# A change to a kernel

A Trainium2 kernel in raw Bass. Each change is traced through the code before it is run; then its result is given, and at the end why.

## The inputs

From the reference program:

~~~python
D_MODEL = 1024
BATCH = 1
SEQ = 1024
DEPTH = 2
DEC_BATCH = 8
DEC_SEQ = 4
PAST_LEN = 4096
PAGE_SIZE = 128
N_HEADS = 8
HEAD_DIM = 64
N_KV_HEADS = 2
GROUP = N_HEADS // N_KV_HEADS
ATTN_W = N_HEADS * HEAD_DIM
KV_W = N_KV_HEADS * HEAD_DIM
CONV_W = D_MODEL - ATTN_W
CONV_K = 3
WINDOW = 128
BLOCK = 128
W_BUF = min(WINDOW, PAST_LEN)
ROPE_THETA = 10000.0
PLE_DIM = 256
EPS = 1e-6
SCALE = HEAD_DIM ** -0.5
NEG = -1e30
IN_W = 2 * ATTN_W + 2 * KV_W + 4 * CONV_W
SPLITS = (ATTN_W, ATTN_W + KV_W, ATTN_W + 2 * KV_W, 2 * ATTN_W + 2 * KV_W,
          2 * ATTN_W + 2 * KV_W + CONV_W, 2 * ATTN_W + 2 * KV_W + 2 * CONV_W,
          2 * ATTN_W + 2 * KV_W + 3 * CONV_W)
kernel_name = "hymba_swa_sink_shortconv_ple_step"
_drawn_inputs = setup_inputs
def setup_inputs(seed: int = 0) -> dict:
    key = jax.random.key(seed)
    ks = jax.random.split(key, 18)
    f32 = jnp.float32
    n = lambda k, s, sc: jax.random.normal(k, s, f32) * sc
    return {
        "x_prompt": n(ks[0], (BATCH, SEQ, D_MODEL), 1.0),
        "x_sample": n(ks[1], (DEC_BATCH, DEC_SEQ, D_MODEL), 1.0),
        "cache_k": n(ks[2], (DEPTH, DEC_BATCH, W_BUF, N_KV_HEADS, HEAD_DIM), 1.0),
        "cache_v": n(ks[3], (DEPTH, DEC_BATCH, W_BUF, N_KV_HEADS, HEAD_DIM), 1.0),
        "state_conv": n(ks[4], (DEPTH, DEC_BATCH, CONV_K - 1, CONV_W), 1.0),
        "p_prompt": n(ks[5], (DEPTH, BATCH, SEQ, PLE_DIM), 1.0),
        "p_sample": n(ks[6], (DEPTH, DEC_BATCH, DEC_SEQ, PLE_DIM), 1.0),
        "g_norm": 1.0 + n(ks[7], (DEPTH, D_MODEL), 0.05),
        "w_in": n(ks[8], (DEPTH, D_MODEL, IN_W), D_MODEL ** -0.5),
        "sinks": n(ks[9], (DEPTH, N_HEADS), 0.5),
        "conv_w": n(ks[10], (DEPTH, CONV_K, CONV_W), CONV_K ** -0.5),
        "w_out": n(ks[11], (DEPTH, D_MODEL, D_MODEL), D_MODEL ** -0.5),
        "w_pg": n(ks[12], (DEPTH, D_MODEL, D_MODEL), D_MODEL ** -0.5),
        "w_pp": n(ks[13], (DEPTH, PLE_DIM, D_MODEL), PLE_DIM ** -0.5),
        "g_final": 1.0 + n(ks[14], (D_MODEL,), 0.05),
    }
def setup_inputs(seed=0):
    import zlib
    import numpy as np
    out = dict(_drawn_inputs(seed))
    spreads = {}
    factors = {'sinks': 8.0}
    for name, (base, spread) in spreads.items():
        noise = np.random.default_rng([zlib.crc32(name.encode()), seed]).standard_normal(out[name].shape)
        drawn = base * np.exp(spread * noise) if base else spread * noise
        out[name] = __import__('jax').numpy.asarray(drawn.astype(out[name].dtype))
    for name, factor in factors.items():
        out[name] = (out[name] * factor).astype(out[name].dtype)
    return out
~~~

## The kernel

This version passes the check below. Parts that the changes do not touch are left out, as marked.

~~~python
from contextlib import ExitStack
import concourse.bass as bass
from concourse import mybir
F32 = mybir.dt.float32
F32R = mybir.dt.float32r
U32 = mybir.dt.uint32
ALU = mybir.AluOpType
ACT = mybir.ActivationFunctionType
AX = mybir.AxisListType
P = 128
NEG = -1e30
EPS = 1e-6
def hybrid_trunk(nc, x_prompt, x_sample, cache_k, cache_v, state_conv, p_prompt, p_sample, g_norm, w_in,
                 sinks, conv_w, w_out, w_pg, w_pp, g_final, rope_cos, rope_sin, decode_mask,
                 y_prompt, y_sample, new_k_prompt, new_v_prompt, new_conv_prompt,
                 new_k_sample, new_v_sample, new_conv_sample):
    DEPTH, D = g_norm.shape
    SEQ = x_prompt.shape[1]
    DB, DS, _ = x_sample.shape
    NS = DB * DS
    T = SEQ + NS
    KT = D // P
    NCH = 3
    CH = T // NCH
    NB = SEQ // P
    PLE = p_prompt.shape[3]
    KP = PLE // P
    HD = cache_k.shape[4]
    H = sinks.shape[1]
    G = H // 2
    WB = cache_k.shape[2]
    CW = conv_w.shape[2]
    SCALE = float(HD) ** -0.5
    AW = H * HD
    LASTB = T - P
    assert T == NCH * CH and CH <= 512 and KT == 8 and HD == 64 and WB == P and G == 4 and CW == 4 * P
    C_Q, C_K, C_V = 0, AW, AW + P
    C_GA = AW + 2 * P
    C_BG, C_CG, C_HC, C_GC = (C_GA + AW + i * CW for i in range(4))
    A_TILES = [("k", 0, C_K)] + [("q", t, C_Q) for t in range(4)] + [("v", 0, C_V)]
# ... lines 41 to 43 left out
    NA = len(A_TILES)
    A_SLOTS, B_SLOTS = NCH * NA, NCH * KT
    GROUPS = A_SLOTS + B_SLOTS + 2 * B_SLOTS
    FT = NA + 2 * KT
    BCAST, KC_TURN, SC_TURN, QPACK, V_TURN = (3, 2), 7, 8, 17, 19
    D0, AT0 = 20, 26
    TAILS = 70
    NU = 2 * NB + 2
    P_LOADS, P_TURNS = (1, 4, 6), (2, 4, 6)
    def start_of(u):
        return AT0 + 12 * u // 5
    def at_slot(slot, **after):
        return [u for u in range(2 * NB) for d in after.values() if start_of(u) + d == slot]
    def decode_at(slot, d):
        return [g for g in range(2) if D0 + 3 * g + d == slot]
    def count(l, u):
        return l * NU + 2 + u
    def owned(l, c):
        return l * (2 * NB + 1) + 1 + 2 * min(NB, -(-(c + 1) * CH // P))
    def loads_of(w):
        f = w % FT
        if f < NA:
            return 2 if A_TILES[f][0] in ("q", "ga") else 1
        return 3 if f < NA + KT else 2
    def loaded_count(w):
        return 16 * sum(loads_of(i) for i in range(w % 2, w + 1, 2))
    def last_group(w):
        l, f = divmod(w, FT)
        if f < NA + KT:
            return l * GROUPS + NCH * f + NCH - 1
        return l * GROUPS + A_SLOTS + B_SLOTS + 2 * (NCH * (f - NA - KT) + NCH) - 1
    def uses(bank, g):
        return (g + 3 - bank) // 4
    def gates(l, kind, j, c):
        return l * B_SLOTS + (0 if kind == "gc" else 4 * NCH) + NCH * j + c + 1
    def exps(l, u):
        return l * (10 * NB + 4) + 4 + 5 * (u + 1)
    NSQ = B_SLOTS - NCH
    NTAIL = 5 + 2 * DS
    CONSTS = 16 * (1 + DEPTH * 4)
    with ExitStack() as ctx:
        at = [nc.sbuf_base + (-nc.sbuf_base) % 32]
        def place(name, shape, dtype, offset=None):
            n = 4
            for s in shape[1:]:
                n *= s
            if offset is None:
                offset = at[0]
                at[0] += n + (-n) % 32
            return nc.alloc_sbuf_tensor_at(name, shape, dtype, offset=offset), offset
        act, raw, rot, qps, vsa, kcT, vc, pw = [], [], [], [], [], [], [], []
        for i in range(2):
# ... lines 96 to 101 left out
            vsa.append(place(f"vsa{i}", [P, NB // 2, 2, 2, HD], F32R, lo + 4 * T)[0])
            kcT.append(place(f"kcT{i}", [P, DB, P], F32, lo + 4 * T + 4096)[0])
            vc.append(place(f"vc{i}", [P, DB, P], F32, lo + 4 * T + 8192)[0])
            pw.append(place(f"pw{i}", [P, 2, 8, P], F32R, lo + 4 * T + 4096)[0])
            if i == 0:
                xfin, _ = place("xfin", [P, KT, T], F32, off)
            else:
                xnat, _ = place("xnat", [P, NB + 1, D], F32, off)
        stage, _ = place("stage", [P, 2, KT + KP, P], F32)
        ws, _ = place("ws", [P, 2, 2, KT + KP, P], F32R)
        kT, off = place("kT", [P, T], F32)
        vsb, _ = place("vsb", [P, NB // 2, 2, 2, HD], F32R)
        vsmp, _ = place("vsmp", [P, P], F32)
        cosT, cos_at = place("cosT", [P, T], F32)
        sinT, _ = place("sinT", [P, T], F32)
        qst, _ = place("qst", [P, 2, G, P], F32R, cos_at)
        kst, _ = place("kst", [P, 2, 2, 2 * P], F32R, cos_at + 2 * G * P * 4)
        pT, _ = place("pT", [P, 2, KP, T], F32R, off)
        rb, _ = place("rb", [P, T], F32)
        up, off = place("up", [P, 2 + SEQ], F32)
        vraw, _ = place("vraw", [P, T], F32, off)
        us, _ = place("us", [P, DB, 2 + DS], F32)
        acc, _ = place("acc", [P, T], F32, off)
        yc, off = place("yc", [P, (NB + 1) * P], F32)
        diag, _ = place("diag", [P, NB + 1, P], F32, off)
        tmp, _ = place("tmp", [P, 2, CH], F32)
        gate, _ = place("gate", [P, 2, CH], F32)
        comb, _ = place("comb", [P, 4, P], F32)
        ptcp, _ = place("ptcp", [P, 2, 4 * P], F32)
        prev_mask, _ = place("prev_mask", [P, P], F32)
        vlast, _ = place("vlast", [P, P], F32)
        ident, _ = place("ident", [P, P], F32)
        ones, _ = place("ones", [P, P], F32)
        dmask, _ = place("dmask", [P, P + NS + G], F32)
        scT, _ = place("scT", [P, 4, 2 * DB], F32)
        utail, _ = place("utail", [P, 4, 2 + NS], F32)
        gT, _ = place("gT", [P, DEPTH + 1, KT], F32)
        cwT, _ = place("cwT", [P, DEPTH, 3, 4], F32)
        sink, _ = place("sink", [P, DEPTH, H], F32)
        sinkd, _ = place("sinkd", [P, DEPTH, 2], F32)
        nsink, _ = place("nsink", [P, DEPTH, H + 2], F32)
        st, _ = place("st", [P, 8, 4], F32)
        nr, _ = place("nr", [P, 7, NB + 1], F32)
        neg, _ = place("neg", [P, 1], F32)
# ... lines 146 to 149 left out
        def v_of(m, b, g):
            half = vsa[m] if b < NB // 2 else vsb
            return half[:, b % (NB // 2), g, :, :].rearrange("p h d -> p (h d)")
        ytmp = yc[:, 0:T].rearrange("p (c n) -> p c n", c=NCH)
        pn = ptcp[:].rearrange("p a n -> p (a n)").rearrange("p (b n) -> p b n", b=4)
        def psum(name, shape):
            return ctx.enter_context(nc.psum_tensor(name, shape, F32))
        ring = psum("ring", [P, 4, 512])
        aux = psum("aux", [P, 4, 512])
        pS = aux[:, 0:2, :].rearrange("p a n -> p (a n)")
        pT1 = aux[:, 2, :]
        pO = aux[:, 3, :]
        x_turns = [aux[:, 0:2, :], aux[:, 2:4, :], ring[:, 2:4, :]]
        y_turns = [pS] + [ring[:, i:i + 2, :].rearrange("p a n -> p (a n)") for i in (0, 2)]
        PARTS = ((0, 5), (5, NB + 1))
        REST = 2 * (NB + 1)
        Y_OF = ((0, 3, 5, 7), (1, 2, 4, 6, 8))
        def y_stored(b):
            e = 0 if b in Y_OF[0] else 1
            return y_ready[e], Y_OF[e].index(b) + 1
        pS4 = pS.rearrange("p (h n) -> p h n", h=4)
        names = """const_made g_in consts_in x_turned x_hi x_sq x_lo
            loaded0 loaded1 w_scaled w_hi w_lo w_used group_done free0 free1 free2 free3
# ... lines 173 to 179 left out
        S = {n: ctx.enter_context(nc.semaphore(n)) for n in names}
        const_made, consts_in = S["const_made"], S["consts_in"]
        loaded = [S["loaded0"], S["loaded1"]]
        free = [S[f"free{i}"] for i in range(4)]
        y_ready = [S["y_ready0"], S["y_ready1"]]
        x_in = [ctx.enter_context(nc.semaphore(f"x_in{b}")) for b in range(NB + 1)]
        group_done, w_hi, w_lo, w_used, w_scaled = (S[n] for n in ("group_done", "w_hi", "w_lo", "w_used", "w_scaled"))
        def cols(c):
            return slice(c * CH, (c + 1) * CH)
        def xblock(b):
            return (b * P, P) if b < NB else (SEQ, NS)
        block = ctx.enter_context(nc.Block())
        @block.sync
        def _(sp):
            for l in range(DEPTH):
                for f in range(FT):
                    w = l * FT + f
                    s = w % 2
                    if w == 1:
                        for b in range(0, NB, 2):
                            sp.dma_start(xnat[:, b, :], x_prompt[0, b * P:(b + 1) * P, :]).then_inc(x_in[b], 16)
                        sp.dma_start(xnat[P - NS:P, NB, :], x_sample.rearrange("b s d -> (b s) d")).then_inc(x_in[NB], 16)
                    if w >= 2:
                        sp.wait_ge(w_lo, w - 1)
# ... lines 204 to 238 left out
                    if f == (1 if l else 2):
                        if l == 0:
                            sp.wait_ge(S["x_turned"], NB + 1)
                        else:
                            sp.wait_ge(group_done, l * GROUPS)
                            sp.wait_ge(S["tail_out"], 16 * NTAIL * l)
                        mx = 1 - l % 2
# ... lines 246 to 265 left out
                        else:
                            sp.dma_start(pn[0:NS, 0, :], p_sample[l].rearrange("b s n -> (b s) n"))\
                              .then_inc(S["p_in"], 16)
            for b in range(NB + 1):
                sp.wait_ge(*y_stored(b))
                if b < NB:
                    sp.dma_start(y_prompt[0, b * P:(b + 1) * P, :], xnat[:, b, :]).then_inc(S["y_out"], 16)
                else:
                    sp.dma_start(y_sample.rearrange("b s d -> (b s) d"), xnat[P - NS:P, b, :]).then_inc(S["y_out"], 16)
            sp.wait_ge(S["y_out"], 16 * (NB + 1))
            sp.wait_ge(S["cache_out"], 16 * 2 * DEPTH)
            sp.wait_ge(S["tail_out"], 16 * NTAIL * DEPTH)
        @block.gpsimd
        def _(pool):
            pool.memset(ident[:], 0.0).then_inc(S["pool_step"], 1)
            pool.memset(prev_mask[:], 1.0).then_inc(S["pool_step"], 1)
            pool.wait_ge(S["pool_step"], 2)
            pool.affine_select(out=ident[:], in_=ident[:], compare_op=ALU.not_equal, fill=1.0, base=0,
                               pattern=[[-1, P]], channel_multiplier=1).then_inc(const_made, 1)
            pool.affine_select(out=prev_mask[:], in_=prev_mask[:], compare_op=ALU.is_gt, fill=0.0, base=0,
                               pattern=[[1, P]], channel_multiplier=-1).then_inc(const_made, 1)
            pool.memset(ones[:], 1.0).then_inc(const_made, 1)
            pool.memset(neg[:], NEG).then_inc(const_made, 1)
            pool.memset(nr[:, 6, NB:NB + 1], 1.0).then_inc(const_made, 1)
            pool.wait_ge(S["g_in"], 16)
            def mask(l, u):
                n = l * (2 * NB - 2) + u - 2
                halves = pw[1 - l % 2]
                pool.wait_ge(S["pl_done"], l * 2 * NB + u + 1)
                pool.affine_select(out=halves[:, 0], in_=halves[:, 1], compare_op=ALU.is_ge, fill=0.0, base=0,
                                   pattern=[[0, 8], [1, P]], channel_multiplier=-1).then_inc(S["masked"], 1)
                pool.wait_ge(S["masked"], 2 * n + 1)
                pool.affine_select(out=halves[:, 1], in_=halves[:, 1], compare_op=ALU.is_gt, fill=0.0, base=0,
                                   pattern=[[0, 8], [-1, P]], channel_multiplier=1).then_inc(S["masked"], 1)
            def masks(l, f, parts):
                for part in parts:
                    for u in at_slot(NCH * (f - 2) + part, split=5):
                        if u >= 2:
                            mask(l, u)
            for l in range(DEPTH):
                for f in range(FT):
                    w = l * FT + f
                    s, n = w % 2, KT if f < NA + KT else KT + KP
                    pool.wait_ge(loaded[s], loaded_count(w))
                    if f < NA:
                        for k in range(0, n, 2):
                            part = stage[:, s, k:k + 2, :]
                            scaled = nc.gpsimd.tensor_tensor(part, part, gT[:, l, k:k + 2].rearrange("p (k a) -> p k a", a=1)
                                                             .to_broadcast([P, 2, P]), ALU.mult)
                        scaled.then_inc(w_scaled, 1)
                    masks(l, f, (1, 2, 3))
                    pool.wait_ge(w_hi, w + 1)
                    for k in range(0, n, 2):
                        rest = nc.gpsimd.tensor_tensor(ws[:, s, 1, k:k + 2, :], stage[:, s, k:k + 2, :],
                                                       ws[:, s, 0, k:k + 2, :].bitcast(F32), ALU.subtract)
                    rest.then_inc(w_lo, 1)
        @block.tensor
        def _(pe):
            def group(g, w, x, tiles, cs, waits=None, last=None):
                out = ring[:, g % 4, 0:CH]
                if g >= 4:
                    pe.wait_ge(free[g % 4], g // 4)
                n = len(tiles)
                for i, (kw, kx) in enumerate(tiles):
                    if waits:
                        pe.wait_ge(*waits(i))
                    for wp, xp in ((0, 0), (0, 1), (1, 0)):
                        mm = nc.tensor.matmul(out, ws[:, w % 2, wp, kw, :], x[:, xp, kx, cs],
                                              start=(i == 0 and wp == 0 and xp == 0), stop=(i == n - 1 and wp == 1))
                mm.then_inc(group_done, 1)
            def scores(l, u):
                b, g = u // 2, u % 2
                n = l * 2 * NB + u + 1
                pe.wait_ge(S["scores_taken"], count(l, u))
                pe.wait_ge(S["qk_hi"], 3 * n)
                pe.wait_ge(S["qk_lo"], 3 * n)
                keys = slice(0, P if b == 0 else 2 * P)
                for t in range(G):
                    for part in range(2):
                        mm = nc.tensor.matmul(pS4[:, t, keys], qst[:, g, t, :], kst[:, g, part, keys],
                                              start=(part == 0), stop=(part == 1))
                mm.then_inc(S["scores_done"], 1)
            def turn(l, u):
                pe.wait_ge(S["probs_ready"], count(l, u) + 1)
                pe.wait_ge(S["pl_done"], l * 2 * NB + u)
                for t in range(4):
                    mm = nc.tensor.transpose(pT1[:, t * P:(t + 1) * P], combs[u % 2][:, t, :], ident[:])
                mm.then_inc(S["p_turned"], 1)
# ... lines 354 to 367 left out
            def decode_cache(l, g):
                rows = slice(g * HD, (g + 1) * HD)
                mx = 1 - l % 2
                pe.wait_ge(S["q_packed"], l + 1)
                pe.wait_ge(S["kc_taken"], l + 1)
                pe.wait_ge(S["v_taken"], 2 * (l + 1))
                pe.wait_ge(S["v_lo"], 2 * (l + 1))
                pe.wait_ge(S["scores_taken"], l * NU + g)
                for i in range(DB):
                    mm = nc.tensor.matmul(pS[:, i * G * DS:(i + 1) * G * DS], kcT[mx][rows, i, :],
                                          qps[mx][rows, i, :, :].rearrange("p a b -> p (a b)"), start=True, stop=True)
                mm.then_inc(S["dcache_done"], 1)
            def decode_scores(l, g):
                rows = slice(g * HD, (g + 1) * HD)
                pe.wait_ge(S["dcache_taken"], 2 * l + g + 1)
                nc.tensor.transpose(pS[:, 512:512 + P], skt, ident[:])
                mm = nc.tensor.matmul(pS[:, 512 + P:512 + P + NS], qps[1 - l % 2][rows].rearrange("p a b c -> p (a b c)"),
                                      kT[rows, SEQ:T], start=True, stop=True)
                mm.then_inc(S["scores_done"], 1)
            def decode_turn(l, g):
                pe.wait_ge(S["probs_ready"], l * NU + g + 1)
                pe.wait_ge(S["pt_taken"], 4 * l + 2 * g)
                pe.wait_ge(S["pl_done"], l * 2 * NB)
                flat = comb[:].rearrange("p a n -> p (a n)")
                nc.tensor.transpose(pT1[:, 0:P], flat[:, 0:P], ident[:])
                mm = nc.tensor.transpose(pT1[0:NS, P:2 * P], flat[:, P:P + NS], ident[:])
                mm.then_inc(S["p_turned"], 1)
# ... lines 395 to 401 left out
                                 skip_group_check=True)
                for i in range(DB):
                    r = slice(i * G * DS, (i + 1) * G * DS)
                    mm = nc.tensor.matmul(pO[rows, r], vc[1 - l % 2][:, i, rows], ptcp[:, 0, r], start=False,
                                          stop=(i == DB - 1), skip_group_check=True)
                mm.then_inc(S["pv_done"], 1)
            def norm_sums(acc_ready, more=False):
                pe.wait_ge(S["acc_done"], acc_ready)
                for b in range(NB + 1):
                    t0 = b * P if b < NB else LASTB
                    mm = nc.tensor.matmul(pT1[:, b:b + 1], acc[:, t0:t0 + P], ones[:, 0:1], start=True, stop=True)
                if not more:
                    mm.then_inc(S["ss_done"], 1)
            def last_sums(part):
                pe.wait_ge(S["sq_out"], DEPTH * B_SLOTS - 1 + part)
                for b in range(*PARTS[part]):
                    t0 = b * P if b < NB else LASTB
                    mm = nc.tensor.matmul(pT1[:, REST + b:REST + b + 1], yc[:, t0:t0 + P], ones[:, 0:1], start=True,
                                          stop=True)
                mm.then_inc(S["ss_done"], 1)
            def broadcast(l):
                pe.wait_ge(S["diag_done"], l + 1)
                for b in range(NB):
                    mm = nc.tensor.matmul(pS[:, b * P:(b + 1) * P], ones[:], diag[:, b, :], start=True, stop=True)
                    if b == 3:
                        mm.then_inc(S["bcast_done"], 1)
                mm = nc.tensor.matmul(pO[:, 0:P], ones[:], diag[:, NB, :], start=True, stop=True)
                mm.then_inc(S["bcast_done"], 1)
            def turn_x(b):
                n = xblock(b)[1]
                pe.wait_ge(x_in[b], 16)
                if b >= 3:
                    pe.wait_ge(S["x_lo"], b - 2)
                for k in range(KT):
                    mm = nc.tensor.transpose(x_turns[b % 3][:, k // 4, (k % 4) * P:(k % 4) * P + n],
                                             xnat[P - n:P, b, k * P:(k + 1) * P], ident[P - n:P, P - n:P])
                mm.then_inc(S["x_turned"], 1)
            pe.wait_ge(const_made, 5)
            for l in range(DEPTH):
# ... lines 441 to 443 left out
                for f in range(NA):
                    w = l * FT + f
                    for c in range(NCH):
# ... lines 447 to 451 left out
                        pe.wait_ge(w_lo, w + 1)
                        waits = None
                        if l and f == 0:
                            waits = lambda i, c=c: (S["out_split"], (l - 1) * B_SLOTS + NCH * i + c + 1)
                        group(g0 + s, w, xa, [(k, k) for k in range(KT)], cols(c), waits)
                        if s == 0 and l:
# ... lines 458 to 504 left out
                for f in range(KT):
                    w = l * FT + NA + f
                    pe.wait_ge(w_lo, w + 1)
                    for c in range(NCH):
                        waits = None
                        if f == 0:
                            waits = lambda i, c=c: (S["mix_split"], l * B_SLOTS + NCH * i + c + 1)
                        group(g0 + NCH * f + c, w, mx, [(k, k) for k in (4, 5, 6, 7, 0, 1, 2, 3)], cols(c), waits)
                        if c == 0 and f in P_TURNS:
# ... lines 514 to 527 left out
                for f in range(KT):
                    w = l * FT + NA + KT + f
                    pe.wait_ge(w_lo, w + 1)
                    for c in range(NCH):
                        s = NCH * f + c
                        if s == 0:
                            pe.wait_ge(S["p_hi"], 3 * (l + 1))
                            pe.wait_ge(S["p_lo"], 3 * (l + 1))
                        if l == DEPTH - 1 and s == B_SLOTS - 1:
                            norm_sums(l * NSQ + B_SLOTS - 2 * NCH, more=True)
                        group(g0 + 2 * s, w, pT, [(KT + k, k) for k in range(KP)], cols(c))
                        waits = None
                        if f == 0:
                            waits = lambda i, c=c: (S["mid_split"], l * B_SLOTS + NCH * i + c + 1)
                        group(g0 + 2 * s + 1, w, xa, [(k, k) for k in range(KT)], cols(c), waits)
            def turn_y(b):
                t0 = b * P if b < NB else LASTB
                pe.wait_ge(S["y_scaled"], B_SLOTS - (b < PARTS[1][0]))
                if b < 3:
                    for i in () if b == 0 else (2 * b - 2, 2 * b - 1):
                        pe.wait_ge(free[i], uses(i, DEPTH * GROUPS))
                else:
                    pe.wait_ge(*y_stored(b - 3))
                for k in range(KT):
                    mm = nc.tensor.transpose(y_turns[b % 3][:, k * P:(k + 1) * P], xfin[:, k, t0:t0 + P], ident[:])
                mm.then_inc(S["y_turned"], 1)
            last_sums(0)
            for b in range(3):
                turn_y(b)
            last_sums(1)
            for b in range(3, NB + 1):
                turn_y(b)
        @block.scalar
        def _(sc):
            def split_weights(w):
                f = w % FT
                n = KT if f < NA + KT else KT + KP
                if f < NA:
                    sc.wait_ge(w_scaled, (w // FT) * NA + f + 1)
                else:
                    sc.wait_ge(loaded[w % 2], loaded_count(w))
                if w >= 2:
                    sc.wait_ge(group_done, last_group(w - 2) + 1)
                    sc.wait_ge(w_lo, w - 1)
                nc.scalar.activation(ws[:, w % 2, 0, 0:n, :], stage[:, w % 2, 0:n, :], ACT.Copy).then_inc(w_hi, 1)
            def bank(g):
                sc.wait_ge(group_done, g + 1)
                return ring[:, g % 4, 0:CH]
            def high(dst, s, ready):
                sc.wait_ge(*ready)
                nc.scalar.activation(dst, tmp[:, s % 2, :], ACT.Copy).then_inc(S["hi_out"], 1)
            with nc.allow_non_contiguous_dma("a few small vectors, one value to a partition"):
                sc.dma_start(gT[:, 0:DEPTH, :], g_norm.rearrange("l (k p) -> p l k", p=P)).then_inc(S["g_in"], 16)
                for b in range(1, NB, 2):
                    sc.dma_start(xnat[:, b, :], x_prompt[0, b * P:(b + 1) * P, :]).then_inc(x_in[b], 16)
            def square_x(b):
                r0 = P - xblock(b)[1]
                if b == NB:
                    sc.wait_ge(const_made, 5)
                if b:
                    sc.wait_ge(S["x_sq"], b)
                nc.scalar.activation(diag[r0:P, 0:KT, :].rearrange("p a n -> p (a n)"), xnat[r0:P, b, :], ACT.Square,
                                     accum_out=nr[r0:P, 6, b:b + 1]).then_inc(S["x_sq"], 1)
            for b in range(NB + 1):
                t0, n = xblock(b)
                sc.wait_ge(S["x_turned"], b + 1)
                src = x_turns[b % 3].rearrange("p a (k n) -> p (a k) n", n=P)[:, :, 0:n]
                nc.scalar.activation(act[0][:, 0, :, t0:t0 + n], src, ACT.Copy).then_inc(S["x_hi"], 1)
                if b == 0:
                    split_weights(0)
                for i in {3: (0,), 4: (1, 2), 5: (3,), 6: (4,), 7: (5,), NB: range(6, NB + 1)}.get(b, ()):
                    square_x(i)
                if b == 6:
                    split_weights(1)
            def y_root(part):
                bs = slice(*PARTS[part])
                sc.wait_ge(S["mean_done"], DEPTH + 1 + part)
                nc.scalar.activation(nr[:, 1, bs], nr[:, 0, bs], ACT.Sqrt).then_inc(S["root_done"], 1)
            def y_evict(b):
                sc.wait_ge(S["y_turned"], b + 1)
                sc.wait_ge(S["r_done"], 1 + (b >= PARTS[1][0]))
                nc.scalar.activation(xnat[:, b, :], y_turns[b % 3], ACT.Copy, scale=nr[:, 5, b:b + 1])\
                  .then_inc(y_ready[1], 1)
            sums = 0
            for l in range(DEPTH):
                xa, mx = act[l % 2], act[1 - l % 2]
                m = 1 - l % 2
                g0 = l * GROUPS
                for s in range(A_SLOTS):
# ... lines 617 to 623 left out
                    for u in at_slot(s, exps=1):
                        sc.wait_ge(S["negm_done"], 2 * (count(l, u) + 1))
                        cb = combs[u % 2]
                        for t in range(4):
                            nc.scalar.activation(cb[:, t, :], cb[:, t, :], ACT.Exp, bias=st[:, 1, t:t + 1],
                                                 scale=SCALE, accum_out=st[:, 4, t:t + 1]).then_inc(S["exp_done"], 1)
                        nc.scalar.activation(st[:, 3, :], st[:, 2, :], ACT.Exp).then_inc(S["exp_done"], 1)
                    for u in at_slot(s, split=-3):
# ... lines 632 to 638 left out
                        key = slice(b % 2 * P, (b % 2 + 1) * P)
                        nc.scalar.activation(qst[own, gg, :, :], raw[m][own, :, tok], ACT.Copy).then_inc(S["qk_hi"], 1)
                        nc.scalar.activation(kst[own, gg, 0, key], kT[own, tok], ACT.Copy).then_inc(S["qk_hi"], 1)
                        nc.scalar.activation(kst[other, gg, 0, key], kT[own, tok], ACT.Copy).then_inc(S["qk_hi"], 1)
                    if s and A_TILES[(s - 1) // NCH][0] == "ga":
                        sums += 1
                        high(mx[:, 0, A_TILES[(s - 1) // NCH][1], cols((s - 1) % NCH)], s, (S["sum_ready"], sums))
                    if s == 0:
                        sc.wait_ge(S["mean_done"], l + 1)
                        nc.scalar.activation(nr[:, 1, :], nr[:, 0, :], ACT.Sqrt).then_inc(S["root_done"], 1)
                    if s == BCAST[min(l, 1)]:
                        sc.wait_ge(S["bcast_done"], 2 * l + 1)
# ... lines 651 to 719 left out
                    if s == TAILS:
                        sc.wait_ge(S["tail_turned"], l + 1)
                        ctail = comb[:].rearrange("p a n -> p (a n)")[0:2 + NS, :]
                        nc.scalar.activation(ctail, pS[0:2 + NS, 0:512], ACT.Copy).then_inc(S["tail_taken"], 1)
                        nc.scalar.activation(ptcp[:, 0, 0:P], pS[:, 512:512 + P], ACT.Copy).then_inc(S["tail_taken"], 1)
                        nc.scalar.activation(ptcp[0:NS, 0, P:2 * P], pS[0:NS, 640:640 + P], ACT.Copy)\
                          .then_inc(S["tail_taken"], 1)
# ... lines 727 to 742 left out
                for s in range(B_SLOTS):
# ... lines 744 to 748 left out
                    if c == 0 and f in P_TURNS:
# ... lines 750 to 754 left out
                        nc.scalar.activation(pT[:, 0, :, t0:t0 + n], pS.rearrange("p (k n) -> p k n", k=KP)[:, :, 0:n],
                                             ACT.Copy).then_inc(S["p_hi"], 1)
                g0 += B_SLOTS
                for s in range(B_SLOTS):
                    f, c = s // NCH, s % NCH
                    w = l * FT + NA + KT + f
                    if c == 0 and w + 1 < DEPTH * FT:
                        split_weights(w + 1)
                    g = g0 + 2 * s + 1
                    src = bank(g)
                    if s >= 2:
                        sc.wait_ge(free[(g - 5) % 4], uses((g - 5) % 4, g - 4))
                    nc.scalar.activation(gate[:, s % 2, :], src, ACT.Sigmoid).then_inc(free[g % 4], 1)
                    if l == DEPTH - 1 and s == B_SLOTS - 1:
                        y_root(0)
                    if l < DEPTH - 1:
                        sums += 1
                        high(mx[:, 0, f, cols(c)], s, (S["sum_ready"], sums))
                        last = tmp[:, s % 2, :]
                    else:
                        sc.wait_ge(S["out_split"], l * B_SLOTS + s + 1)
                        last = xfin[:, f, cols(c)]
                    if s >= 2 * NCH:
                        sc.wait_ge(S["acc_done"], l * NSQ + s - 2 * NCH + 1)
                    nc.scalar.activation(acc[:, cols(c)] if f == 0 else ytmp[:, c, :], last, ACT.Square)\
                      .then_inc(S["sq_out"], 1)
                    if l == DEPTH - 1:
                        if s == 0:
                            sc.wait_ge(S["gf_in"], 16)
                        nc.scalar.activation(last, last, ACT.Copy, scale=gT[:, DEPTH, f:f + 1]).then_inc(S["y_scaled"], 1)
            for b in (1, 2):
                y_evict(b)
            y_root(1)
            for b in (4, 6, 8):
                y_evict(b)
        @block.vector
        def _(ve):
            V = nc.vector
            steps = [0]
            def link(ins):
                steps[0] += 1
                ins.then_inc(S["dve_step"], 1)
                ve.wait_ge(S["dve_step"], steps[0])
            def mean(n, sums, bs=slice(0, NB + 1)):
                V.tensor_scalar(nr[:, 0, bs], sums, 1.0 / D, EPS, ALU.mult, ALU.add).then_inc(S["mean_done"], 1)
            def norm_scale(n, bs=slice(0, NB + 1)):
                ve.wait_ge(S["root_done"], n + 1)
                link(V.reciprocal(nr[:, 2, bs], nr[:, 1, bs]))
                link(V.tensor_tensor(nr[:, 3, bs], nr[:, 2, bs], nr[:, 2, bs], ALU.mult))
                link(V.scalar_tensor_tensor(nr[:, 4, bs], nr[:, 3, bs], -0.5, nr[:, 0, bs], ALU.mult, ALU.mult))
                last = V.scalar_tensor_tensor(nr[:, 5, bs], nr[:, 4, bs], 1.5, nr[:, 2, bs], ALU.add, ALU.mult)
                if n < DEPTH:
                    link(last)
                else:
                    last.then_inc(S["r_done"], 1)
                    ve.wait_ge(S["r_done"], n - DEPTH + 1)
            def bank(g):
                ve.wait_ge(group_done, g + 1)
                return ring[:, g % 4, 0:CH]
            highs = [0]
            def low(x, t, c, s, done):
                dst, hi = x[:, 1, t, cols(c)], x[:, 0, t, cols(c)]
                highs[0] += 1
                ve.wait_ge(S["hi_out"], highs[0])
                V.tensor_tensor(dst, tmp[:, s % 2, :], hi.bitcast(F32), ALU.subtract).then_inc(done, 1)
# ... lines 820 to 826 left out
            def add_squares(l, s):
                f, c = s // NCH, s % NCH
                if l == DEPTH - 1 and f == KT - 1:
                    return
                ve.wait_ge(S["sq_out"], l * B_SLOTS + s + 1)
                if f == 0:
                    return
                if f >= 2:
                    ve.wait_ge(S["acc_done"], l * NSQ + s - 2 * NCH + 1)
                V.tensor_tensor(acc[:, cols(c)], acc[:, cols(c)], ytmp[:, c, :], ALU.add).then_inc(S["acc_done"], 1)
            for l in range(DEPTH):
                xa, mx = act[l % 2], act[1 - l % 2]
                m = 1 - l % 2
                g0 = l * GROUPS
                if l:
                    ve.wait_ge(S["ss_done"], l)
                    mean(l, pT1[:, 0:NB + 1])
                else:
# ... lines 845 to 876 left out
                def divide(l, u):
                    ve.wait_ge(S["exp_done"], exps(l, u))
                    link(V.tensor_tensor(st[:, 5, :], st[:, 4, :], st[:, 3, :], ALU.add))
                    ve.wait_ge(S["probs_ready"], count(l, u))
                    V.reciprocal(st[:, 6, :], st[:, 5, :]).then_inc(S["inverse_ready"], 1)
                def decode_divide(l, g):
                    flat = comb[:].rearrange("p a n -> p (a n)")[:, 0:P + NS]
                    ve.wait_ge(S["exp_done"], exps(l, -1) - 2 + 2 * g)
                    link(V.tensor_tensor(st[:, 5, 0:1], st[:, 4, 0:1], st[:, 3, 0:1], ALU.add))
                    link(V.reciprocal(st[:, 6, 0:1], st[:, 5, 0:1]))
                    V.tensor_scalar(flat, flat, st[:, 6, 0:1], None, ALU.mult).then_inc(S["probs_ready"], 1)
                def scores_of(l, u):
                    b, gg = u // 2, u % 2
                    U = count(l, u)
# ... lines 891 to 902 left out
                def decode_scores_of(l, gg):
                    U = l * NU + gg
                    flat = comb[:].rearrange("p a n -> p (a n)")[:, 0:P + NS]
                    ve.wait_ge(S["scores_done"], U + 1)
                    V.tensor_tensor(flat, pS[:, 512:512 + P + NS], dmask[:, 0:P + NS], ALU.add).then_inc(S["scores_taken"], 1)
                    ve.wait_ge(S["scores_taken"], U + 1)
                    link(V.tensor_reduce(st[:, 0, 0:1], flat, AX.X, ALU.max))
                    V.scalar_tensor_tensor(st[:, 1, 0:1], st[:, 0, 0:1], -SCALE, nsink[:, l, H + gg:H + gg + 1],
                                           ALU.mult, ALU.min).then_inc(S["negm_done"], 1)
                    ve.wait_ge(S["negm_done"], 2 * U + 1)
                    V.tensor_tensor(st[:, 2, 0:1], st[:, 1, 0:1], sinkd[:, l, gg:gg + 1], ALU.add)\
                     .then_inc(S["negm_done"], 1)
                def split_low(l, u):
                    b, gg = u // 2, u % 2
                    own, other = slice(gg * HD, (gg + 1) * HD), slice((1 - gg) * HD, (2 - gg) * HD)
                    tok = slice(b * P, (b + 1) * P)
                    key = slice(b % 2 * P, (b % 2 + 1) * P)
                    ve.wait_ge(S["qk_hi"], 3 * (l * 2 * NB + u) + 2)
                    V.tensor_tensor(qst[other, gg, :, :], raw[m][own, :, tok], qst[own, gg, :, :].bitcast(F32),
                                    ALU.subtract).then_inc(S["qk_lo"], 1)
                    for half in (own, other):
                        V.tensor_tensor(kst[half, gg, 1, key], kT[own, tok],
                                        kst[own, gg, 0, key].bitcast(F32), ALU.subtract).then_inc(S["qk_lo"], 1)
                def probs_low(l, u):
                    which = 0 if u < 2 else 1
                    flat = "p a n -> p (a n)"
                    ve.wait_ge(S["ph_done"], l * 2 * NB + u + 1)
                    V.tensor_tensor(pw[m][:, which, 4:8, :].rearrange(flat), pT1,
                                    pw[m][:, which, 0:4, :].bitcast(F32).rearrange(flat), ALU.subtract)\
                     .then_inc(S["pl_done"], 1)
                def take_o(l, u):
                    b, gg = u // 2, u % 2
                    own = slice(gg * HD, (gg + 1) * HD)
                    ve.wait_ge(S["o_shifted"], l * 2 * NB + u + 1)
                    V.tensor_tensor(raw[m][own, :, b * P:(b + 1) * P], pO[own, :].rearrange("p (t n) -> p t n", t=4),
                                    ot[own, :].rearrange("p (t n) -> p t n", t=4), ALU.add).then_inc(S["o_taken"], 1)
# ... lines 939 to 1030 left out
                behind(A_SLOTS + 1)
                ve.wait_ge(S["mix_split"], (l + 1) * B_SLOTS)
                g0 += A_SLOTS
                for s in range(B_SLOTS):
# ... lines 1035 to 1038 left out
                    t = tmp[:, s % 2, :]
                    V.tensor_tensor(t, bank(g), xa[:, 0, f, cols(c)].bitcast(F32), ALU.add).then_inc(free[g % 4], 1)
                    ve.wait_ge(free[g % 4], uses(g % 4, g + 1))
                    V.tensor_tensor(t, t, xa[:, 1, f, cols(c)].bitcast(F32), ALU.add).then_inc(S["sum_ready"], 1)
                    if c == 0 and f in P_TURNS:
                        i = P_TURNS.index(f)
                        ve.wait_ge(S["p_hi"], 3 * l + i + 1)
                        t0, n = (i * 512, 512) if i < 2 else (SEQ, NS)
                        V.tensor_tensor(pT[:, 1, :, t0:t0 + n], pS.rearrange("p (k n) -> p k n", k=KP)[:, :, 0:n],
                                        pT[:, 0, :, t0:t0 + n].bitcast(F32), ALU.subtract).then_inc(S["p_lo"], 1)
                low(xa, KT - 1, NCH - 1, B_SLOTS - 1, S["mid_split"])
                g0 += B_SLOTS
                for s in range(B_SLOTS):
# ... lines 1052 to 1055 left out
                        add_squares(l, s - 1)
                    g = g0 + 2 * s
                    t = tmp[:, s % 2, :]
                    x = xfin[:, f, cols(c)]
                    if l == DEPTH - 1:
                        link(V.tensor_tensor(x, xa[:, 0, f, cols(c)].bitcast(F32), xa[:, 1, f, cols(c)].bitcast(F32), ALU.add))
                    src = bank(g)
                    ve.wait_ge(free[(g + 1) % 4], uses((g + 1) % 4, g + 2))
                    V.tensor_tensor(t, src, gate[:, s % 2, :], ALU.mult).then_inc(free[g % 4], 1)
                    ve.wait_ge(free[g % 4], uses(g % 4, g + 1))
                    if l < DEPTH - 1:
                        link(V.tensor_tensor(t, t, xa[:, 0, f, cols(c)].bitcast(F32), ALU.add))
                        V.tensor_tensor(t, t, xa[:, 1, f, cols(c)].bitcast(F32), ALU.add).then_inc(S["sum_ready"], 1)
                    else:
                        V.tensor_tensor(x, x, t, ALU.add).then_inc(S["out_split"], 1)
                if l < DEPTH - 1:
                    low(mx, KT - 1, NCH - 1, B_SLOTS - 1, S["out_split"])
                add_squares(l, B_SLOTS - 1)
            def scale_y(b):
                ve.wait_ge(S["y_turned"], b + 1)
                V.tensor_scalar(xnat[:, b, :], y_turns[b % 3], nr[:, 5, b:b + 1], None, ALU.mult).then_inc(y_ready[0], 1)
            def y_norm(part):
                bs = slice(*PARTS[part])
                ve.wait_ge(S["ss_done"], DEPTH + part)
                link(V.tensor_scalar(nr[:, 4, bs], pT1[:, bs], 1.0 / D, EPS, ALU.mult, ALU.add))
                V.scalar_tensor_tensor(nr[:, 0, bs], pT1[:, REST + bs.start:REST + bs.stop], 1.0 / D, nr[:, 4, bs],
                                       ALU.mult, ALU.add).then_inc(S["mean_done"], 1)
                norm_scale(DEPTH + part, bs)
            y_norm(0)
            scale_y(0)
            y_norm(1)
            for b in (3, 5, 7):
                scale_y(b)
_INS = ["x_prompt", "x_sample", "cache_k", "cache_v", "state_conv", "p_prompt", "p_sample", "g_norm", "w_in",
        "sinks", "conv_w", "w_out", "w_pg", "w_pp", "g_final"]
def _constants(seq, batch, steps, past, head_dim, group, window):
    import numpy as np
    inv = (10000.0 ** (-np.arange(0, head_dim, 2) / head_dim)).astype(np.float32)
    pos = np.concatenate([np.arange(seq), np.tile(past + np.arange(steps), batch)]).astype(np.float32)
# ... lines 1095 to 1102 left out
    return (np.tile(cos, (4, 1)), np.concatenate([-sin, sin] * 2, 0),
            np.concatenate([mask, flags], 1).astype(np.float32))
def kernel(**inputs):
# ... lines 1106 to 1111 left out
    def give(name, a):
        arrays[f"in_{name}_dram"] = a
        args.append(nc.dram_tensor(f"in_{name}_dram", a.shape, _mybir.dt.from_np(a.dtype), kind="ExternalInput").ap())
# ... lines 1115 to 1126 left out
    for i, s in enumerate(outs):
        args.append(nc.dram_tensor(f"out_{i}_dram", s, f32, kind="ExternalOutput").ap())
# ... lines 1129 to 1132 left out
~~~

## The check

Each version is built for the chip and then run in the instruction-level simulator with its race detector on. The run must end, and the outputs must be finite and agree with the reference within bounds. A version can fail by a data race, a semaphore race, a deadlock, NaN or inf, wrong values, a read of memory that it has not written, or a refusal by the build. The simulator fills memory that was never written with NaN and refuses most reads of bytes that still belong to an earlier tile. The race detector takes semaphore waits and drains, with what follows from them, as order. Queue order serves between TensorE's matmuls and transposes, except in the row-tile case below; on another engine it does not order a compute instruction's write after an earlier compute instruction's read, whatever the distance. It also counts as data races, when nothing orders them, two engines on one PSUM bank and 32-partition quadrant, reads included; two matmuls from different row tiles of one tiling mode into one bank and quadrant; and two Pool instructions in which different Q7 cores both read or both write the same 16 partitions, the cores being counted from each operand's start partition. A wait on an engine's compute instruction covers its earlier compute instructions. Most reads of SBUF or PSUM bytes last written under another tensor's name are refused, padding included.

## Change 1, to the kernel above

~~~diff
--- before.py
+++ after.py
@@ -105,6 +105,7 @@
             pw.append(place(f"pw{i}", [P, 2, 8, P], F32R, lo + 4 * T + 4096)[0])
             if i == 0:
                 xfin, _ = place("xfin", [P, KT, T], F32, off)
+                ynat, _ = place("ynat", [P, 2, D], F32, lo)
             else:
                 xnat, _ = place("xnat", [P, NB + 1, D], F32, off)
         stage, _ = place("stage", [P, 2, KT + KP, P], F32)
@@ -161,9 +162,15 @@
         pO = aux[:, 3, :]
         x_turns = [aux[:, 0:2, :], aux[:, 2:4, :], ring[:, 2:4, :]]
         y_turns = [pS] + [ring[:, i:i + 2, :].rearrange("p a n -> p (a n)") for i in (0, 2)]
-        PARTS = ((0, 5), (5, NB + 1))
+        y_turns.append(aux[:, 2:4, :].rearrange("p a n -> p (a n)"))
+        PARTS = ((0, 2), (2, 5), (5, NB + 1))
         REST = 2 * (NB + 1)
-        Y_OF = ((0, 3, 5, 7), (1, 2, 4, 6, 8))
+        Y_OF = ((0, 2, 5, 7), (1, 3, 4, 6, 8))
+        Y_AT = (0, 3, 0, 1, 2, 0, 1, 2, 0)
+        def y_part(b):
+            return [p for p, (a, z) in enumerate(PARTS) if a <= b < z][0]
+        def y_of(b):
+            return ynat[:, b, :] if b < 2 else xnat[:, b, :]
         def y_stored(b):
             e = 0 if b in Y_OF[0] else 1
             return y_ready[e], Y_OF[e].index(b) + 1
@@ -269,7 +276,7 @@
             for b in range(NB + 1):
                 sp.wait_ge(*y_stored(b))
                 if b < NB:
-                    sp.dma_start(y_prompt[0, b * P:(b + 1) * P, :], xnat[:, b, :]).then_inc(S["y_out"], 16)
+                    sp.dma_start(y_prompt[0, b * P:(b + 1) * P, :], y_of(b)).then_inc(S["y_out"], 16)
                 else:
                     sp.dma_start(y_sample.rearrange("b s d -> (b s) d"), xnat[P - NS:P, b, :]).then_inc(S["y_out"], 16)
             sp.wait_ge(S["y_out"], 16 * (NB + 1))
@@ -405,20 +412,33 @@
                     mm = nc.tensor.matmul(pO[rows, r], vc[1 - l % 2][:, i, rows], ptcp[:, 0, r], start=False,
                                           stop=(i == DB - 1), skip_group_check=True)
                 mm.then_inc(S["pv_done"], 1)
-            def norm_sums(acc_ready, more=False):
+            def norm_sums(acc_ready, part=None):
                 pe.wait_ge(S["acc_done"], acc_ready)
-                for b in range(NB + 1):
+                for b in range(NB + 1) if part is None else range(*PARTS[part]):
                     t0 = b * P if b < NB else LASTB
                     mm = nc.tensor.matmul(pT1[:, b:b + 1], acc[:, t0:t0 + P], ones[:, 0:1], start=True, stop=True)
-                if not more:
+                if part is None:
                     mm.then_inc(S["ss_done"], 1)
             def last_sums(part):
-                pe.wait_ge(S["sq_out"], DEPTH * B_SLOTS - 1 + part)
+                norm_sums((DEPTH - 1) * NSQ + (KT - 2) * NCH, part)
+                pe.wait_ge(S["sq_out"], DEPTH * B_SLOTS - 2 + part)
                 for b in range(*PARTS[part]):
                     t0 = b * P if b < NB else LASTB
                     mm = nc.tensor.matmul(pT1[:, REST + b:REST + b + 1], yc[:, t0:t0 + P], ones[:, 0:1], start=True,
                                           stop=True)
                 mm.then_inc(S["ss_done"], 1)
+            def turn_y(b):
+                t0 = b * P if b < NB else LASTB
+                pe.wait_ge(S["y_scaled"], B_SLOTS - 2 + y_part(b))
+                last = [i for i in range(b) if Y_AT[i] == Y_AT[b]]
+                if last:
+                    pe.wait_ge(*y_stored(last[-1]))
+                elif Y_AT[b] in (1, 2):
+                    for i in (2 * Y_AT[b] - 2, 2 * Y_AT[b] - 1):
+                        pe.wait_ge(free[i], uses(i, DEPTH * GROUPS))
+                for k in range(KT):
+                    mm = nc.tensor.transpose(y_turns[Y_AT[b]][:, k * P:(k + 1) * P], xfin[:, k, t0:t0 + P], ident[:])
+                mm.then_inc(S["y_turned"], 1)
             def broadcast(l):
                 pe.wait_ge(S["diag_done"], l + 1)
                 for b in range(NB):
@@ -533,29 +553,24 @@
                         if s == 0:
                             pe.wait_ge(S["p_hi"], 3 * (l + 1))
                             pe.wait_ge(S["p_lo"], 3 * (l + 1))
-                        if l == DEPTH - 1 and s == B_SLOTS - 1:
-                            norm_sums(l * NSQ + B_SLOTS - 2 * NCH, more=True)
                         group(g0 + 2 * s, w, pT, [(KT + k, k) for k in range(KP)], cols(c))
                         waits = None
                         if f == 0:
                             waits = lambda i, c=c: (S["mid_split"], l * B_SLOTS + NCH * i + c + 1)
                         group(g0 + 2 * s + 1, w, xa, [(k, k) for k in range(KT)], cols(c), waits)
-            def turn_y(b):
-                t0 = b * P if b < NB else LASTB
-                pe.wait_ge(S["y_scaled"], B_SLOTS - (b < PARTS[1][0]))
-                if b < 3:
-                    for i in () if b == 0 else (2 * b - 2, 2 * b - 1):
-                        pe.wait_ge(free[i], uses(i, DEPTH * GROUPS))
-                else:
-                    pe.wait_ge(*y_stored(b - 3))
-                for k in range(KT):
-                    mm = nc.tensor.transpose(y_turns[b % 3][:, k * P:(k + 1) * P], xfin[:, k, t0:t0 + P], ident[:])
-                mm.then_inc(S["y_turned"], 1)
-            last_sums(0)
-            for b in range(3):
-                turn_y(b)
+                        if l == DEPTH - 1 and s == B_SLOTS - 2:
+                            last_sums(0)
+                            turn_y(0)
+                            pe.wait_ge(S["mean_done"], DEPTH + 1)
+                            turn_y(1)
+            pe.wait_ge(*y_stored(1))
             last_sums(1)
-            for b in range(3, NB + 1):
+            turn_y(2)
+            turn_y(3)
+            turn_y(4)
+            pe.wait_ge(S["mean_done"], DEPTH + 2)
+            last_sums(2)
+            for b in range(5, NB + 1):
                 turn_y(b)
         @block.scalar
         def _(sc):
@@ -605,8 +620,8 @@
                 nc.scalar.activation(nr[:, 1, bs], nr[:, 0, bs], ACT.Sqrt).then_inc(S["root_done"], 1)
             def y_evict(b):
                 sc.wait_ge(S["y_turned"], b + 1)
-                sc.wait_ge(S["r_done"], 1 + (b >= PARTS[1][0]))
-                nc.scalar.activation(xnat[:, b, :], y_turns[b % 3], ACT.Copy, scale=nr[:, 5, b:b + 1])\
+                sc.wait_ge(S["r_done"], 1 + y_part(b))
+                nc.scalar.activation(y_of(b), y_turns[Y_AT[b]], ACT.Copy, scale=nr[:, 5, b:b + 1])\
                   .then_inc(y_ready[1], 1)
             sums = 0
             for l in range(DEPTH):
@@ -761,12 +776,15 @@
                     if c == 0 and w + 1 < DEPTH * FT:
                         split_weights(w + 1)
                     g = g0 + 2 * s + 1
+                    if l == DEPTH - 1 and s == B_SLOTS - 1:
+                        y_root(0)
+                        y_evict(1)
                     src = bank(g)
                     if s >= 2:
                         sc.wait_ge(free[(g - 5) % 4], uses((g - 5) % 4, g - 4))
                     nc.scalar.activation(gate[:, s % 2, :], src, ACT.Sigmoid).then_inc(free[g % 4], 1)
                     if l == DEPTH - 1 and s == B_SLOTS - 1:
-                        y_root(0)
+                        y_root(1)
                     if l < DEPTH - 1:
                         sums += 1
                         high(mx[:, 0, f, cols(c)], s, (S["sum_ready"], sums))
@@ -782,9 +800,8 @@
                         if s == 0:
                             sc.wait_ge(S["gf_in"], 16)
                         nc.scalar.activation(last, last, ACT.Copy, scale=gT[:, DEPTH, f:f + 1]).then_inc(S["y_scaled"], 1)
-            for b in (1, 2):
-                y_evict(b)
-            y_root(1)
+            y_evict(3)
+            y_root(2)
             for b in (4, 6, 8):
                 y_evict(b)
         @block.vector
@@ -834,6 +851,16 @@
                 if f >= 2:
                     ve.wait_ge(S["acc_done"], l * NSQ + s - 2 * NCH + 1)
                 V.tensor_tensor(acc[:, cols(c)], acc[:, cols(c)], ytmp[:, c, :], ALU.add).then_inc(S["acc_done"], 1)
+            def scale_y(b):
+                ve.wait_ge(S["y_turned"], b + 1)
+                V.tensor_scalar(y_of(b), y_turns[Y_AT[b]], nr[:, 5, b:b + 1], None, ALU.mult).then_inc(y_ready[0], 1)
+            def y_norm(part):
+                bs = slice(*PARTS[part])
+                ve.wait_ge(S["ss_done"], DEPTH + part)
+                link(V.tensor_scalar(nr[:, 4, bs], pT1[:, bs], 1.0 / D, EPS, ALU.mult, ALU.add))
+                V.scalar_tensor_tensor(nr[:, 0, bs], pT1[:, REST + bs.start:REST + bs.stop], 1.0 / D, nr[:, 4, bs],
+                                       ALU.mult, ALU.add).then_inc(S["mean_done"], 1)
+                norm_scale(DEPTH + part, bs)
             for l in range(DEPTH):
                 xa, mx = act[l % 2], act[1 - l % 2]
                 m = 1 - l % 2
@@ -1059,6 +1086,9 @@
                     x = xfin[:, f, cols(c)]
                     if l == DEPTH - 1:
                         link(V.tensor_tensor(x, xa[:, 0, f, cols(c)].bitcast(F32), xa[:, 1, f, cols(c)].bitcast(F32), ALU.add))
+                    if l == DEPTH - 1 and s == B_SLOTS - 1:
+                        y_norm(0)
+                        scale_y(0)
                     src = bank(g)
                     ve.wait_ge(free[(g + 1) % 4], uses((g + 1) % 4, g + 2))
                     V.tensor_tensor(t, src, gate[:, s % 2, :], ALU.mult).then_inc(free[g % 4], 1)
@@ -1071,20 +1101,10 @@
                 if l < DEPTH - 1:
                     low(mx, KT - 1, NCH - 1, B_SLOTS - 1, S["out_split"])
                 add_squares(l, B_SLOTS - 1)
-            def scale_y(b):
-                ve.wait_ge(S["y_turned"], b + 1)
-                V.tensor_scalar(xnat[:, b, :], y_turns[b % 3], nr[:, 5, b:b + 1], None, ALU.mult).then_inc(y_ready[0], 1)
-            def y_norm(part):
-                bs = slice(*PARTS[part])
-                ve.wait_ge(S["ss_done"], DEPTH + part)
-                link(V.tensor_scalar(nr[:, 4, bs], pT1[:, bs], 1.0 / D, EPS, ALU.mult, ALU.add))
-                V.scalar_tensor_tensor(nr[:, 0, bs], pT1[:, REST + bs.start:REST + bs.stop], 1.0 / D, nr[:, 4, bs],
-                                       ALU.mult, ALU.add).then_inc(S["mean_done"], 1)
-                norm_scale(DEPTH + part, bs)
-            y_norm(0)
-            scale_y(0)
             y_norm(1)
-            for b in (3, 5, 7):
+            scale_y(2)
+            y_norm(2)
+            for b in (5, 7):
                 scale_y(b)
 _INS = ["x_prompt", "x_sample", "cache_k", "cache_v", "state_conv", "p_prompt", "p_sample", "g_norm", "w_in",
         "sinks", "conv_w", "w_out", "w_pg", "w_pp", "g_final"]
~~~

### Trace

1. Hunks in order.
- `ynat` [P, 2, D] F32 placed at `lo` for i = 0.
- `y_turns[3]` = aux banks 2–3 (pT1, pO); PARTS becomes three; new Y_OF, Y_AT, `y_part`, `y_of`.
- SP stores blocks 0 and 1 from `ynat`.
- `norm_sums` takes a part; `last_sums` calls it and waits on `sq_out` 46+part; `turn_y` is rewritten on Y_AT, `y_scaled`, `free`.
- PE: the old `norm_sums(more=True)` goes; part 0 and turns 0, 1 move behind slot s = 22; new tail.
- `y_evict` uses `r_done` 1+y_part, `y_of`, Y_AT.
- ACT: `y_root(0)`, `y_evict(1)` before the Sigmoid of s = 23, `y_root(1)` after it; tail `y_evict(3)`, `y_root(2)`, 4, 6, 8.
- DVE: helpers move up; `y_norm(0)`, `scale_y(0)` inside s = 23; tail `y_norm(1)`, `scale_y(2)`, `y_norm(2)`, 5, 7.

2. Constants. T = 1056, CH = 352, NB = 8, B_SLOTS = 24, NSQ = 21, REST = 18, DEPTH = 2. Chunks: c0 = 0–351, c1 = 352–703, c2 = 704–1055. In l = 1, s = 21, 22, 23 are f = 7, c = 0, 1, 2.

3. Do the counts cover each part? Part 0 is blocks 0–1, columns 0–255, inside c0. Part 1 is blocks 2–4, columns 256–639, c0 and c1. Part 2 is blocks 5–8, columns 640–1055 (LASTB = 928). After slot s of l = 1, `sq_out` = 24+s+1: 46, 47, 48 for s = 21, 22, 23, equal to `DEPTH * B_SLOTS - 2 + part`. `y_scaled` = s+1: 22, 23, 24, equal to `B_SLOTS - 2 + y_part(b)`. `acc_done`: 21 from l = 0, plus 18 for f = 1..6 in l = 1 (f = 7 returns early), 39 in all; the new wait is 21 + 6·3 = 39, the old 21 + 24 − 6 = 39. The counts agree.

4. Can the early PE waits be met? After slot 22's groups PE waits for `acc_done` 39 and `sq_out` 46. The Square of s = 21 needs `out_split` 46, from DVE slot 21, which needs only slot 21's groups. `acc_done` 39 comes from `add_squares(1, 20)`, called in slot 21 as `add_squares(l, s - 1)`; the condition around that call lies in left-out lines. No need of slot 23 appears here.

5. The PE wait behind `turn_y(0)`, `mean_done` ≥ 3. Values 1 and 2 come from `mean` in l = 0 and 1; 3 comes from `y_norm(0)`, placed in DVE slot 23 before `src = bank(g)`. DVE must first finish slot 22: groups g0+44, g0+45 are issued, and `free[(g + 1) % 4]` comes from ACT's Sigmoid of s = 22. ACT slot 22 waits on `out_split` 47 (DVE slot 22) and `acc_done` 21+22−6+1 = 38. All met. `y_norm(0)` waits `ss_done` ≥ 2: 1 from `norm_sums` of layer 1, 2 from `last_sums(0)`. So `mean_done` reaches 3 with slot 23's groups still unissued.

6. Root and scale of part 0. ACT at s = 23: `split_weights` is skipped (c = 2); `y_root(0)` waits `mean_done` 3, raises `root_done` to 3; `norm_scale(2)` waits n+1 = 3 and raises `r_done` to 1. `y_evict(1)` waits `y_turned` ≥ 2 and `r_done` ≥ 1; PE issues `turn_y(0)`, then `turn_y(1)` after `mean_done` 3. `scale_y(0)` waits `y_turned` ≥ 1. PE then issues slot 23's groups, whose `free` waits concern slot 21's banks, released long before. This chain has no cycle.

7. Bank 2 of aux under `turn_y(1)`. The transposes overwrite pT1 and pO. `y_norm(0)` reads pT1 twice, the second read carrying `mean_done`, the first linked ahead of it; `pe.wait_ge(S["mean_done"], DEPTH + 1)` orders both. `last_sums(1)` writes pT1 again only after `pe.wait_ge(*y_stored(1))` = `y_ready[1]` ≥ 1, raised by `y_evict(1)`, the reader of banks 2–3. `turn_y(0)` writes banks 0–1 while DVE reads bank 2: different banks. The earlier pS readers are ordered by the `p_hi`/`p_lo` waits at s = 0.

8. ACT at s = 23 after the Sigmoid. The order on ACT is: Sigmoid of group g0+47, then `y_root(1)`, then `sc.wait_ge(S["out_split"], 48)`, Square, scale. `y_root(1)` runs `sc.wait_ge(S["mean_done"], DEPTH + 1 + part)` = 4. Who gives 4? `y_norm(1)`, after DVE's loop. Does DVE reach it without ACT going past `y_root(1)`? DVE slot 23 needs group g0+46 and the Sigmoid's `free` increment, both ahead of `y_root(1)`; it raises `out_split` to 48. `add_squares(1, 23)` returns before its `sq_out` wait since f = 7. `y_norm(1)` waits `ss_done` ≥ 3, from `last_sums(1)`: `y_ready[1]` ≥ 1 (step 6), `acc_done` 39, `sq_out` 47 (slot 22). None needs the Square of s = 23. The suspected cycle does not close: `mean_done` reaches 4.

9. Tail. `root_done` 4 lets `norm_scale(3)` raise `r_done` to 2. `turn_y(2)`: Y_AT 0, last = [0], waits `y_ready[0]` ≥ 1; `y_scaled` 23. `turn_y(3)`, `turn_y(4)`: ring banks 0–1 and 2–3, `free[i]` ≥ uses(i, 2·GROUPS), all groups, given by slot 23's Sigmoid and DVE multiply. Then `mean_done` ≥ 4 keeps `last_sums(2)`'s bank-2 writes behind `y_norm(1)`'s reads; `sq_out` 48 follows `y_root(1)`. `y_evict(3)` needs `y_turned` 4, `r_done` 2; `y_root(2)` needs `mean_done` 5 from `y_norm(2)` (`ss_done` 4), behind `scale_y(2)` (`y_turned` 3). Turns 5, 6, 7, 8 wait for stores of 2, 3, 4, 5: `y_ready[0]` 2, `y_ready[1]` 2, 3, `y_ready[0]` 3, matching the orders 0, 2, 5, 7 on DVE and 1, 3, 4, 6, 8 on ACT. Every wait is reachable.

10. pT1 values. Each sum is one `start=True, stop=True` matmul to its own column; the Trainium skill, "PSUM — Partial Sum Buffer", says the first flag clears bits, not data, so neighbours survive. Parts 1 and 2 write their columns afresh after `turn_y(1)`. The `nr` slices of the three parts are disjoint; `scale_y` reads `nr[:, 5]` after `ve.wait_ge(S["r_done"], …)`.

11. `xnat` writes. `xnat` sits on i = 1's `off`, under `act[1]` by appearance, the `xa` of l = 1. `scale_y(2)` follows `y_turned` 3, a PE increment after all groups, and DVE's own read of `xa` in s = 23 is linked. ACT's evicts follow `y_turned` ≥ 4, behind the `free` waits.

12. `ynat` at `lo`. It spans 2·1024·4 = 8192 bytes. `xfin` spans 8·1056·4 = 33792 bytes from `off`, still read by turns 2–8. Does `ynat` overlap it, or slot 23's operands `pT`, `ws`, `xa`? The definition of `lo` is in left-out lines 96–101. Printed tenants at `lo + 4T` (vsa, kcT, pw) belong to attention of l = 1 (m = 0), finished before phase B's `mix_split` waits. `xfin` passes while placed at `off`; no printed line puts `lo` inside it. Phase B's PE reads of `mx` precede `y_turned` 1. SP reads `ynat` under its own name after `y_stored`.

13. Forecast. No cycle, miscount or bank conflict follows from the printed lines. The riskiest new accesses are `turn_y(1)` over pT1 and `last_sums(1)` after it, closed by the `mean_done` ≥ 3 and `y_stored(1)` waits. The open point is the unseen `lo`. A pass is expected.

Verdict before the run: it passes the check (chance of passing: 77 in 100).

### Result

The version passed the check. It also gave the right result on a Trainium2 chip.

## Why change 1 passed

A near version failed with a data race:

~~~text
PsumBankConflict: PSUM bank conflict (core 0): PE WRITE(aux) and the earlier DVE READ(aux) both use PSUM bank 6, partitions 0-31, and nothing orders them: the earlier instruction is DVE instruction #1244 and engine PE is only synchronized with DVE instructions through #1242.
Prior Instruction I-14060 : DVE TensorScalarPtr wait:S[ss_done]>=3 out=[dt.float32@nr_102_set+38:[[63, 128], [1, 3]]] in=[dt.float32@aux_set+1026:[[2048, 128], [1, 3]], 0.0009765625, 0.000001] op0=AluOpType.mult reverse0=False op1=AluOpType.add reverse1=False apply_transpose=False is_tensor_scalar_addr=False is_scalar_tensor_tensor=False is_tensor_tensor_scan=False negate_second_output=False  update:S[dve_step]++1
[cut]
~~~

From that version to this one:

~~~diff
--- before.py
+++ after.py
@@ -569,4 +569,5 @@
             turn_y(3)
             turn_y(4)
+            pe.wait_ge(S["mean_done"], DEPTH + 2)
             last_sums(2)
             for b in range(5, NB + 1):
~~~

The tightest place is `pT1` = `aux[:, 2, :]`, which PE rewrites for each part while DVE reads the previous part. The rule is that two engines on one PSUM bank and quadrant need an order, even at disjoint columns. The message names the shared bank and quadrant and the missing order; that disjoint columns do not help is what the Trainium skill, "PSUM — Partial Sum Buffer", states.

I-14060 is the first instruction of `y_norm(1)`. It waits on `ss_done` ≥ 3, reads `aux_set+1026` (1024 + 2, columns 2–4) and writes `nr` at 38 = 4·9 + 2.

The message does not name the PE write. It is likely the `norm_sums` call that opens `last_sums(2)`, columns 5–8. That call waits only on `acc_done` 39 and comes before the `sq_out` 48 wait. The `sq_out` wait would have ordered it through `y_root(1)`. PE's latest DVE knowledge, #1242, is likely the multiply of s = 23 that raises `free`.

`pe.wait_ge(S["mean_done"], DEPTH + 2)` closes the gap. The value 4 rides on `y_norm(1)`'s second read, and the first read is linked ahead of it.

In the earlier kernel all `norm_sums` ran before any `y_norm`, and its `last_sums(1)` wrote only after `sq_out` 48, which lay behind `y_root(0)`. No chip run of the near version is shown (not run).

The trace in hindsight. Step 9 decided it: "`mean_done` ≥ 4 keeps `last_sums(2)`'s bank-2 writes behind `y_norm(1)`'s reads". It did not note that `norm_sums` writes before the `sq_out` wait, and step 13 ranked other accesses as riskiest.

Step 9 has one false phrase: the `free` counts are "given by slot 23's Sigmoid and DVE multiply". The last users of the four ring banks are groups g0+44 to g0+47, so two counts come from slot 22 and two from slot 23.

Steps 4, 5, 11 and 12 rested on left-out lines: the condition around `add_squares`, the first `mean` and `norm_sums` calls, and the places of `xnat` and `lo`. The pass and the correct chip result settle the doubt about `ynat` at `lo` for these inputs. Step 12 also misplaces two tenants: of the three it names only `vsa` starts at `lo + 4T`, while `kcT` and `pw` start 4096 bytes later, at `lo` + 8320, past the end of `ynat`'s 8192 bytes.

To carry over. When a final reduction is split into parts that share one PSUM bank, check that the first matmul of each part, including one in a helper called ahead of the function's own wait, is ordered behind the other engine's last read of the previous part. Disjoint columns do not protect it.
